# A change to a kernel

A Trainium2 kernel in raw Bass. Each change is traced through the code before it is run; then its result is given, and at the end why.

## The inputs

From the reference program:

~~~python
D_MODEL = 1024
BATCH = 1
SEQ = 256
DEPTH = 2
GLA_HEADS = 4
GLA_VW = D_MODEL // 2
GLA_DV = GLA_VW // GLA_HEADS
GLA_KW = GLA_VW // 2
GLA_DK = GLA_KW // GLA_HEADS
GLA_LORA = 16
GLA_TAU = 16.0
GLA_CHUNK = 64
RWKV_W = D_MODEL - GLA_VW
RWKV_HEAD = 64
RWKV_HEADS = RWKV_W // RWKV_HEAD
RWKV_W_LORA = 32
RWKV_A_LORA = 32
RWKV_G_LORA = 96
RWKV_LNX_EPS = 64e-5
ATT_HEADS = 8
ATT_HEAD = D_MODEL // ATT_HEADS
IDX_HEADS = 8
IDX_DIM = 64
TOPK_MAX = 256
Q_BLOCK = 128
ROPE_THETA = 10000.0
NEG = -1e30
PEER_HEADS = 8
PEER_DKEY = 128
PEER_NKEYS = 128
PEER_N_EXPERTS = PEER_NKEYS * PEER_NKEYS
PEER_TOPK = 16
PEER_TOKEN_BLOCK = 128
DN_ALPHA = (2 * DEPTH) ** 0.25
DN_BETA = (8 * DEPTH) ** -0.25
LN_EPS = 1e-5
N_EVEN = (DEPTH + 1) // 2
N_ODD = DEPTH // 2
GLA_SPLITS = (GLA_KW, GLA_KW, GLA_VW, GLA_VW, GLA_LORA)
RWKV_SPLITS = (RWKV_W, RWKV_W, RWKV_W, RWKV_W_LORA, RWKV_A_LORA, RWKV_G_LORA)
GLA_IN = sum(GLA_SPLITS)
RWKV_IN = sum(RWKV_SPLITS)
F32 = jnp.float32
def setup_inputs(seed=0):
    out = dict(first_inputs(seed))
    for name, value in second_inputs(seed + 1).items():
        if name != "x":
            out[name + "_2"] = value
    return out
def setup_inputs(seed=0):
    import zlib
    import numpy as np
    out = dict(_drawn_inputs(seed))
    spreads = {}
    factors = {'gla_a_b': 3.246,
     'rwkv_w2': 8.0,
     'rwkv_lnx_b': 2.705,
     'norm_mix_g_2': 3.392,
     'conv_b_2': 11.827,
     'conv_ln_g_2': 18.013,
     'conv_ln_b_2': 16.28,
     'hgrn_onorm_g_2': 8.0,
     'norm_xa_g_2': 8.0,
     'norm_mem_g_2': 7.655,
     'router_group_b_2': 64.0,
     'router_expert_b_2': 43.904,
     'final_norm_g_2': 7.858,
     'norm_ffn_g_2': 8.0,
     'router_group_w_2': 3.857,
     'router_expert_w_2': 3.713,
     'moe_w_gate_2': 3.492,
     'moe_w_up_2': 3.306,
     'moe_w_down_2': 3.3}
    for name, (base, spread) in spreads.items():
        noise = np.random.default_rng([zlib.crc32(name.encode()), seed]).standard_normal(out[name].shape)
        drawn = base * np.exp(spread * noise) if base else spread * noise
        out[name] = jnp.asarray(drawn.astype(out[name].dtype))
    for name, factor in factors.items():
        out[name] = (out[name] * factor).astype(out[name].dtype)
    return out
~~~

## The kernel

This version passes the check below. Parts that the changes do not touch are left out, as marked.

~~~python
from contextlib import ExitStack
import numpy as np
import concourse.bass as bass
from concourse import mybir
ALU = mybir.AluOpType
ACT = mybir.ActivationFunctionType
AXX = mybir.AxisListType.X
F32 = mybir.dt.float32
U32 = mybir.dt.uint32
I32 = mybir.dt.int32
F32R = mybir.dt.float32r
P = 128
# ... lines 13 to 26 left out
NKEYS = 128
# ... lines 28 to 32 left out
JC = 2
TG = 32
JG = 8
PEER_SLOTS = NKEYS // JC
# ... lines 37 to 62 left out
for _name, _n in [("ident", 128), ("iota", 128),
# ... lines 64 to 66 left out
                  ("causal", 512), ("ones", 128)]:
# ... lines 68 to 81 left out
def shape_constants():
# ... lines 83 to 88 left out
    put("ident", np.eye(P))
# ... lines 90 to 108 left out
    put("causal", m)
    put("ones", np.ones((P, P)))
    return c
def two_blocks(nc, x, mem, consts, cols, rows, small, subk, wfix, peer, moe, gtab, ctab, kvtab, out):
# ... lines 113 to 130 left out
    ps = nc.alloc_psum_tensor("ps", [P, 8, 512], F32)
# ... lines 132 to 146 left out
    def K(name, *shape):
        o, n = CONST[name]
        v = con[:, o:o + n]
        return v.rearrange("p (a b) -> p a b", a=shape[0]) if len(shape) == 2 else v
# ... lines 151 to 156 left out
    def bank(b, *shape):
        v = ps[:, b, :]
        n = 1
        for d in shape:
            n *= d
        v = v[:, 0:n] if shape else v
        if len(shape) == 2:
            return v.rearrange("p (a b) -> p a b", a=shape[0])
        if len(shape) == 3:
            return v.rearrange("p (a b c) -> p a b c", a=shape[0], b=shape[1])
        return v
# ... lines 168 to 174 left out
    ident = K("ident")
    sems = {}
    def S(name):
        if name not in sems:
            sems[name] = nc.alloc_semaphore(name)
        return sems[name]
    full = [S(f"slot{s}_loaded") for s in range(NSLOT)]
    used = {"gqk": ("ein_mm", 2), "gsm": ("ein_mm", 4), "gv": ("ein_mm", 6), "gg": ("ein_mm", 8),
            "rr": ("ein_mm", 10), "rk": ("ein_mm", 12), "rv": ("ein_mm", 14),
            "eo0": ("eo_mm", 1), "eo1": ("eo_mm", 2),
            "oqi": ("odd_tensor", 1), "okv": ("odd_tensor", 2), "oq0": ("odd_tensor", 3), "oq1": ("odd_tensor", 4),
            "oo0": ("odd_tensor", 14), "oo1": ("odd_tensor", 15),
            "co": ("yc_mm", 1), "ho": ("yr_mm", 2), "mo0": ("mo_mm", 1), "mo1": ("mo_mm", 2),
            "xq0": ("xa_mm", 2), "xq1": ("xa_mm", 4), "xk0": ("memory_mm", 6), "xk1": ("memory_mm", 8),
            "xv0": ("memory_mm", 10), "xv1": ("memory_mm", 12), "xo0": ("xo_mm", 1), "xo1": ("xo_mm", 2)}
    for n, name in enumerate(["w2a", "w2g", "w2q", "w2f", "w2i", "w2gr", "w2gc0", "w2gc1", "w2gq0", "w2gq1"]):
        used[name] = ("in2_mm", 2 * n + 2)
    for l in range(2):
        used |= {f"pq{l}0": ("pq_mm", 4 * l + 2), f"pq{l}1": ("pq_mm", 4 * l + 4)}
    at_seq = {n: name for name, n in SEQ.items() if name in FIX}
    before_peer, after_peer = (SEQ["pq01"], SEQ["pq11"]), (SEQ["oqi"], SEQ["w2a"])
    def chunk_wait(pe, n):
        pe.wait_ge(full[n % NSLOT], 16 * (n // NSLOT + 1))
    ROWS_T = {use: 4 * n for n, use in enumerate(
        ["xt0", "ct0", "xtp0", "xto", "oqt", "xtp1", "xt1", "mt", "xxt", "xft"])}
    EVEN_ACT = {step: n + 1 for n, step in enumerate(
        ["act_gz", "act_gz2", "gla_l", "gla_exp", "rw_small", "rw_sig", "rw_sig2", "rw_g", "rw_nrm", "rw_exp"])}
    EVEN_DVE = {step: n + 1 for n, step in enumerate(
        ["gla_z", "gla_b", "gla_qk", "rw_mix", "gla_state", "rw_free", "rw_sq", "rw_L", "rw_sq2", "rw_rk", "rw_tilde"])}
    ODD_PE = {"oin_mm": 1, "oi_mm": 5, "os_mm": 6, "ol_mm": 8, "opt_mm": 10, "oo_mm": 11, "oout_mm": 14}
    ODD_ACT = {"oin_ev": 1, "os_ev": 5, "oexp": 7}
    ODD_DVE = {"oi_rot": 1, "oi_ev": 2, "oq_rot": 3, "olog": 4, "op": 5, "opt_ev": 6, "oo_ev": 7}
    NORM = {key: n + 1 for n, key in enumerate(
        ["gla", "lnx", "ln0", "nm", "lnf0", "ln1", "lnf1", "n1", "lnc", "ho", "nx", "nf", "fn"])}
    dve_steps = [0]
    def link(ins):
# ... lines 211 to 216 stand in the diff
                for k in range(4):
                    c = (4 * q + k) * P
                    last = pe.transpose(ps[:, 2 * tt + q, k * P:(k + 1) * P], src[:, tt, c:c + P], ident)
                last.then_inc(S("rows_turned"), 1)
    def take_transposed(dve, dst, use, gain=None):
        for tt in range(TT):
            for q in range(2):
                g = 2 * tt + q
                dve.wait_ge(S("rows_turned"), ROWS_T[use] + g + 1)
                if gain is None:
                    dve.tensor_copy(dst[:, 4 * q:4 * q + 4, tt * P:(tt + 1) * P], bank(g, 4, P)).then_inc(S("rows_taken"), 1)
                else:
                    for k in range(4):
                        last = dve.tensor_scalar(dst[:, 4 * q + k, tt * P:(tt + 1) * P], ps[:, g, k * P:(k + 1) * P],
                                                 col(gain, 4 * q + k), None, ALU.mult)
                    last.then_inc(S("rows_taken"), 1)
    def pe_channels(pe, w, c0, n, rhs, b, o, kd=KD):
        for k in range(kd):
            last = pe.matmul(ps[0:n, b, o:o + T], w[:, k, c0:c0 + n], rhs[:, k, :], start=(k == 0), stop=(k == kd - 1))
        return last
    def pe_tokens(pe, w, c0, n, lhs, tt, b, kd=KD):
        for k in range(kd):
            last = pe.matmul(ps[:, b, 0:n], lhs[:, k, tt * P:(tt + 1) * P], w[:, k, c0:c0 + n],
                             start=(k == 0), stop=(k == kd - 1))
        return last
    def slot(name, cols_, kd=KD):
        return ring[:, SEQ[name] % NSLOT, 0:kd * cols_].rearrange("p (k n) -> p k n", k=kd)
    def layer_norm_rows(dve, key, n_parts, src, width, eps, tmp):
        for i in range(n_parts):
            for h in range(width // 512):
                link(dve.bn_stats(tmp[:, i, 6 * h:6 * h + 6], src(i)[:, 512 * h:512 * h + 512]))
            link(dve.bn_aggr(tmp[:, i, 12:14], tmp[:, i, 0:6 * (width // 512)]))
# ... lines 249 to 321 left out
    def even_tensor(pe):
# ... lines 323 to 364 left out
        for tt in range(TT):
            for i in range(2):
                o = (2 * tt + i) * P
                last = pe.transpose(ps[:, 5, o:o + P], gl_ko[:, i, tt * P:(tt + 1) * P], ident)
# ... lines 369 to 416 left out
        for tt in range(TT):
            for i in range(4):
                o = 8 * tt + 2 * i
                last = pe.matmul(ps[:, 0, o:o + 2], tmp_[:, i, tt * P:(tt + 1) * P], K("ind2"), start=True, stop=True)
        last.then_inc(mm, 1)
        pe.wait_ge(S("even_vector"), EVEN_DVE["rw_sq2"])
        for i in range(4):
            for tt in range(TT):
                o = (i % 2) * T + tt * P
                last = pe.matmul(ps[:, i // 2, o:o + P], kinv[:, 8 * tt + 2 * i:8 * tt + 2 * i + 2, :].rearrange("p h e -> p (h e)"),
                                 ident,
# ... lines 428 to 430 left out
        for tt in range(TT):
            for i in range(4):
                o = 8 * tt + 2 * i
                last = pe.matmul(ps[:, 2, o:o + 2], tmp_[:, i, tt * P:(tt + 1) * P], K("ind2"), start=True, stop=True)
# ... lines 435 to 443 left out
        for i in range(4):
# ... lines 445 to 449 left out
            for n, src in enumerate((at, bh, kh, v_)):
                for tt in range(TT):
                    o = (2 * (n % 2) + tt) * P
                    last = pe.transpose(ps[:, n // 2, o:o + P], src[:, i, tt * P:(tt + 1) * P], ident)
# ... lines 454 to 479 left out
            for p in range(2):
                for tt in range(TT):
                    o = (2 * p + tt) * P
                    last = pe.transpose(ps[:, 0, o:o + P], R[:, p, tt, :], ident)
# ... lines 484 to 509 left out
                for tt in range(TT):
                    o = (2 * p + tt) * 64
                    pe.matmul(ps[:, 2, o:o + 64], R[:, p, tt, :], Xnv[:, p, tt, :], start=True, stop=True)
                    last = pe.matmul(ps[64 * p:64 * p + 64, 7, tt * P:(tt + 1) * P], atok[:, tt, 64 * p:64 * p + 64],
                                     R[:, p, tt, :], start=True, stop=True)
            last.then_inc(mm, 1)
        mm, ev = S("ch_mm"), S("ch_ev")
        pe.wait_ge(S("rw_ev"), 64)
        pe.wait_ge(S("rw_ea"), 32)
        for c in range(NC64):
            q, tt = slice(64 * (c % 2), 64 * (c % 2) + 64), c // 2
            if c > 0:
                pe.wait_ge(ev, 2 * c)
                for h in range(8):
                    last = pe.matmul(ps[q, 0, 64 * h:64 * h + 64], AhT[:, h // 2, 64 * c:64 * c + 64],
                                     Spad[:, c, h, :], start=True, stop=True)
                last.then_inc(mm, 1)
            if c < NC64 - 1:
                pe.wait_ge(ev, 2 * c + 1)
                for i in range(4):
                    last = pe.matmul(ps[:, 1, i * P:(i + 1) * P], bhtok[q, tt, i * P:(i + 1) * P],
                                     Uu[q, tt, i * P:(i + 1) * P], start=True, stop=True)
                last.then_inc(mm, 1)
        pe.wait_ge(ev, 7)
        for tt in range(TT):
            for h in range(8):
                i, p = h // 2, h % 2
                pe.matmul(ps[:, 4 + tt, 64 * h:64 * h + 64], BR[:, i, (2 * p + tt) * P:(2 * p + tt + 1) * P],
                          Uu[:, tt, 64 * h:64 * h + 64], start=True, stop=False, skip_group_check=True)
                for c in range(2 * tt, 2 * tt + 2):
                    if c > 0:
                        q = 64 * (c % 2)
# ... lines 542 to 547 stand in the diff
        for h in range(2):
            name = f"eo{h}"
            chunk_wait(pe, SEQ[name])
            for tt in range(TT):
                last = pe_tokens(pe, slot(name, 512), 0, 512, catT, tt, 4 + 2 * h + tt)
            last.then_inc(S("eo_mm"), 1)
    def even_scalar(act):
        mm, ev = S("ein_mm"), S("ein_ev")
        act.wait_ge(mm, 1)
        act.copy(gqT, bank(0, 2, T)).then_inc(ev, 1)
        act.wait_ge(mm, 2)
        act.copy(gkT, bank(1, 2, T)).then_inc(ev, 1)
        act.wait_ge(S("even_clear"), 1)
        act.wait_ge(mm, 3)
        act.copy(galT[0:16, :], ps[0:16, 2, 0:T])
        act.copy(rsm[0:32, 0, 1:T + 1], ps[0:32, 2, T:2 * T]).then_inc(ev, 1)
        act.wait_ge(mm, 4)
        act.copy(rsm[0:32, 1, 1:T + 1], ps[0:32, 3, 0:T])
        act.copy(rsm[0:96, 2, 1:T + 1], ps[0:96, 3, T:2 * T]).then_inc(ev, 1)
        act.wait_ge(S("even_vector"), EVEN_DVE["gla_z"])
        act.activation(gl_l, gl_la, ACT.Abs).then_inc(S("even_scalar"), 1)
        act.wait_ge(S("even_scalar"), EVEN_ACT["act_gz"])
        act.activation(gl_l, gl_l, ACT.Exp, scale=-1.0).then_inc(S("even_scalar"), 1)
        act.wait_ge(S("even_scalar"), EVEN_ACT["act_gz2"])
        act.activation(gl_l, gl_l, ACT.Ln, bias=1.0).then_inc(S("even_scalar"), 1)
        for g in range(4, 6):
            act.wait_ge(mm, g + 1)
            act.copy(gv[:, g - 4, :], bank(g % 4)).then_inc(ev, 1)
        for g in range(6, 8):
            act.wait_ge(mm, g + 1)
            act.activation(gg[:, g - 6, :], bank(g % 4), ACT.Silu).then_inc(ev, 1)
        act.wait_ge(S("even_vector"), EVEN_DVE["gla_b"])
# ... lines 580 to 645 left out
    def even_vector(dve):
# ... lines 647 to 655 left out
        for i in range(2):
            for c in range(NC64):
                q = slice(c * C64, (c + 1) * C64)
                last = dve.tensor_tensor_scan(gl_b[:, i, q], K("ones")[:, 0:C64], gl_la[:, i, q], 0.0, ALU.mult, ALU.add)
# ... lines 660 to 672 left out
        for h2 in range(2):
            dve.wait_ge(mm, 2 + h2)
            dve.copy_predicated(AT[:, h2], over(K("incl64").bitcast(U32), 1, 4), bank(6 + h2, 4, P)).then_inc(ev, 1)
# ... lines 676 to 717 left out
        for i in range(4):
            for c in range(NC64):
                q = slice(c * C64, (c + 1) * C64)
                last = dve.tensor_tensor_scan(L_[:, i, q], K("ones")[:, 0:C64], ld_[:, i, q], 0.0, ALU.mult, ALU.add)
# ... lines 722 to 765 left out
        def mask(name, n=TT):
            return over(K(name), 1, n)
        for i in range(4):
# ... lines 769 to 777 left out
            dve.tensor_tensor(R4, Wd.rearrange("p a b t -> p (a b) t"), over(ident, 1, 4), ALU.add).then_inc(ev, 1)
# ... lines 779 to 901 left out
    def memory_turned(pe):
        pe.wait_ge(S("mem_normed"), 1)
        pe.wait_ge(S("h_gelu"), PEER_SLOTS)
        for tt in range(TT):
            for q in range(2):
                for k in range(4):
                    c = (4 * q + k) * P
                    last = pe.transpose(ps[:, 2 * tt + q, k * P:(k + 1) * P], memtok[:, tt, c:c + P], ident)
# ... lines 910 to 955 left out
        last.then_inc(S("mem_normed"), 1)
    def load_memory(pool):
        pool.wait_ge(S("h_mm"), JC * PEER_SLOTS)
        pool.dma_start(memtok, mem.rearrange("(a p) d -> p a d", p=P)).then_inc(S("mem_in"), 16)
    lnst2 = A(23680, TT, 16)
    GROUPS = T // 8
    SHARE = TG // 8
    BLOCK = JG // JC
    NB = 4
    EXP_AT, SLOTS_AT, GATES_FROM, GATES_TO = 23, 30, 32, 60
    MEMORY_AT = 20
    def groups_at(c):
        first, many = GATES_FROM, GATES_TO - GATES_FROM
        return [g for g in range(GROUPS) if first + g * many // GROUPS == c]
    half_full = [S(f"half{h}_loaded") for h in range(2 * NSLOT)]
    g_stored = [S(f"g_stored{q}") for q in range(2)]
    h_stored = [S(f"h_stored{q}") for q in range(2)]
    block_in = [S(f"block{q}_loaded") for q in range(2)]
    def three_passes(pe, dst, lhs, rhs, start, stop, **kw):
        (lh, ll), (rh, rl_) = lhs, rhs
        pe.matmul(dst, lh, rh, start=start, stop=False, **kw)
        pe.matmul(dst, lh, rl_, start=False, stop=False, **kw)
        return pe.matmul(dst, ll, rh, start=False, stop=stop, **kw)
    def half_slot(h):
        return ring[:, (3, 0, 1, 2)[h // 2], 2048 * (h % 2):2048 * (h % 2) + 2048]
    def u_loaded(l, c):
        return half_full[c % 4], 16 * (24 * l + c // 4 + 1)
    def v_loaded(l, c):
        h = c % 8
        return half_full[h], 16 * ((24 * l + 16 if h < 4 else 8 * l) + c // 8 + 1)
    def u_raw(c, j):
        return half_slot(c % 4)[:, j * D:(j + 1) * D].rearrange("p (k e) -> p k e", k=KD)
# ... lines 988 to 993 stand in the diff
        g = 0
        for name in (f"pq{l}0", f"pq{l}1"):
            chunk_wait(pe, SEQ[name])
            for h in range(2):
                for i in range(2):
                    last = pe_channels(pe, slot(name, 512), (2 * h + i) * P, P, xT, 4 + g, i * T)
                last.then_inc(S("pq_mm"), 1)
                g += 1
        pe.wait_ge(S("pq_ev"), 4 * l + 4)
        pe.wait_ge(S("subk_in"), 16 * l + 16)
        for tt in range(TT):
            for c in range(2):
                q = slice(64 * c, 64 * c + 64)
                for h4 in range(2):
                    for h in range(4):
                        last = pe.matmul(ps[:, 4 * tt + 2 * c + h4, h * P:(h + 1) * P],
                                         qTp[q, 4 * h4 + h, tt * P:(tt + 1) * P], skT[q, 4 * h4 + h, :],
                                         start=True, stop=True)
                    last.then_inc(S("psc_mm"), 1)
        hb, gb = PEER_SLOTS * l, GROUPS * l
        def experts_h(c):
            if c >= 2:
                pe.wait_ge(S("h_gelu"), hb + c - 1)
            for j in range(JC):
                m = JC * (hb + c) + j
                pe.wait_ge(S("w1_lo"), m + 1)
                for k in range(KD):
                    last = three_passes(pe, ps[:, c % 2, j * T:(j + 1) * T],
                                        (u_hi[m % NB][:, k, :], u_lo[m % NB][:, k, :]),
                                        (xT_hi[:, k, :], xT_lo[:, k, :]), k == 0, k == KD - 1)
                last.then_inc(S("h_mm"), 1)
        def turn_slots():
            pe.wait_ge(S("slots_ready"), 2 * l + 1)
            for n, src in enumerate((slotI, slotJ, slotG)):
                for tt in range(TT):
                    o = (2 * (n % 2) + tt) * P
                    last = pe.transpose(ps[:, 6 + n // 2, o:o + P], src[:, tt, :], ident)
# ... lines 1031 to 1040 left out
        def experts_y(c):
            pe.wait_ge(S("coef"), hb + c + 1)
            for j in range(JC):
                m = JC * (hb + c) + j
                pe.wait_ge(S("w2_lo"), m + 1)
                for tt in range(TT):
                    q = slice(tt * P, (tt + 1) * P)
                    for h in range(2):
                        d = slice(512 * h, 512 * h + 512)
                        last = three_passes(pe, bank(4 + 2 * tt + h), (coef_hi[c % 2][:, j, q], coef_lo[c % 2][:, j, q]),
                                            (v_hi[m % NB][:, d], v_lo[m % NB][:, d]),
                                            c == 0 and j == 0, c == PEER_SLOTS - 1 and j == JC - 1)
# ... lines 1053 to 1055 left out
        for c in range(PEER_SLOTS):
# ... lines 1057 to 1062 left out
        for c in range(PEER_SLOTS):
# ... lines 1064 to 1066 left out
    def peer_scalar(act, l):
        hb, gb = PEER_SLOTS * l, GROUPS * l
# ... lines 1069 to 1086 left out
        def gelu(c):
# ... lines 1088 to 1092 left out
            act.activation(h_out[q % 2][:, at:at + JC, :], bank(c % 2, JC, T), ACT.Gelu).then_inc(S("h_gelu"), 1)
            if c % BLOCK == BLOCK - 1:
                act.wait_ge(S("h_gelu"), hb + c + 1)
# ... lines 1096 to 1108 left out
        def split_v(c, j):
# ... lines 1110 to 1112 left out
            if c == 1:
                act.wait_ge(S("h_mm"), JC * (hb + PEER_SLOTS))
# ... lines 1115 to 1117 left out
        def round_coef(c):
            act.wait_ge(S("coef_full"), hb + c + 1)
            if c == 1:
                act.wait_ge(S("h_mm"), JC * (hb + PEER_SLOTS))
# ... lines 1122 to 1128 left out
        for c in range(PEER_SLOTS):
            if c + 2 < PEER_SLOTS:
                split_u(c + 2, 0)
            if c == PEER_SLOTS - 1:
# ... lines 1133 to 1136 left out
            if c + 2 < PEER_SLOTS:
# ... lines 1138 to 1143 left out
        for c in range(1, PEER_SLOTS):
# ... lines 1145 to 1152 left out
    def peer_vector(dve, l):
        hb, gb = PEER_SLOTS * l, GROUPS * l
# ... lines 1155 to 1213 left out
        for n in range(4):
            link(dve.tensor_tensor(oneh[n % 2], along((pa, pb)[n % 2][:, n // 2, :], TOPK),
                                   over(K("iota")[:, 0:TOPK], 1, P), ALU.is_equal))
# ... lines 1217 to 1234 left out
        def one_hots(g):
# ... lines 1236 to 1238 left out
            dve.tensor_tensor(ohJ[u], over(K("iota"), 1, 8), along(JT[:, t8], P), ALU.is_equal).then_inc(S("g_j"), 1)
            dve.tensor_tensor(ohI[u], over(K("iota"), 1, 8), along(IT[:, t8], P), ALU.is_equal)
            dve.wait_ge(S("g_j"), gb + g + 1)
            dve.tensor_tensor(ohJ[u], ohJ[u], along(GT[:, t8], P), ALU.mult).then_inc(S("g_onehot"), 1)
        for c in range(PEER_SLOTS):
            for g in groups_at(c):
                while done < min(c + 2, PEER_SLOTS):
                    residue_u()
                one_hots(g)
        while done < PEER_SLOTS:
# ... lines 1249 to 1266 left out
        for c in range(PEER_SLOTS):
# ... lines 1268 to 1275 left out
        dve.wait_ge(S("y_mm"), JC * PEER_SLOTS * (l + 1))
# ... lines 1277 to 1286 left out
    def load_peer(sp, l):
        hb, gb = PEER_SLOTS * l, GROUPS * l
# ... lines 1289 to 1296 left out
        def load_v(c):
            if c >= 8:
                sp.wait_ge(S("w2_lo"), JC * (hb + c - 7))
            elif c < 4:
                sp.wait_ge(S("w1_lo"), JC * (hb + PEER_SLOTS - 4 + c + 1))
# ... lines 1302 to 1304 left out
            else:
                sp.wait_ge(S("h_mm"), JC * (hb + PEER_SLOTS))
# ... lines 1307 to 1317 left out
            sp.dma_start(h_in[q].rearrange("p j t -> p (j t)"), htab[:, JG * T * b:JG * T * (b + 1)])\
              .then_inc(block_in[q], 16)
        for c in range(PEER_SLOTS):
            load_u(c)
        load_v(0)
        load_v(1)
        load_block(0)
        load_block(1)
        for c in range(2, 8):
            load_v(c)
        for c in range(PEER_SLOTS):
            if c + 8 < PEER_SLOTS:
                load_v(c + 8)
            if c % BLOCK == BLOCK - 1 and c // BLOCK + 2 < PEER_SLOTS // BLOCK:
                load_block(c // BLOCK + 2)
    def select_pool(pool, l):
        tv5 = tv.rearrange("p (a c h) k -> p a c h k", a=TT, c=2)
        for tt in range(TT):
            pool.wait_ge(S("keys_best"), TT * l + tt + 1)
            for h in range(8):
                last = pool.tensor_tensor(cand[:, tt, h, :].rearrange("p (a b) -> p a b", a=TOPK),
                                          along(tv5[:, tt, 0, h, :], TOPK), over(tv5[:, tt, 1, h, :], 1, TOPK), ALU.add)
            last.then_inc(S("sums"), 1)
    q_raw, qi_raw, kv_raw = A(0, TT, D), A(2048, TT, 512), A(3072, TT, 328)
    q_rot, rotA, rotB = A(3776, TT, D), A(5824, D), A(6848, D)
    qT, qi_rot, qiT = A(7872, 8, T), A(9920, TT, 512), A(10944, 4, T)
    k_rot, kT, ki_rot, kiT = A(11968, TT, P), A(12224, T), A(12480, TT, P), A(12736, T)
    wis = A(12992, TT, 8)
    relu_s = A(13008, TT * 8, T)
    score, selm, negm = A(17104, TT, T), A(17616, TT, T), A(18128, TT, T)
    logit, pT = A(3776, 8, T), A(5824, 2, 8 * P)
    m8, hmax, hsum = A(18640, TT, 8), A(18656, 8), A(18664, 8)
# ... lines 1350 to 1355 stand in the diff
        for n, (name, w) in enumerate((("oqi", 512), ("okv", 328), ("oq0", 512), ("oq1", 512))):
            chunk_wait(pe, SEQ[name])
            for tt in range(TT):
                last = pe_tokens(pe, slot(name, w), 0, w, xT, tt, 2 * ((n + 2) % 4) + tt)
            last.then_inc(S("odd_tensor"), 1)
        pe.wait_ge(S("odd_vector"), ODD_DVE["oi_rot"])
        for tt in range(TT):
            for i in range(4):
                o = (2 * (i % 2) + tt) * P
                last = pe.transpose(ps[:, 4 + i // 2, o:o + P], qi_rot[:, tt, i * P:(i + 1) * P], ident)
        for n, src in enumerate((k_rot, ki_rot)):
            for tt in range(TT):
                o = (2 * n + tt) * P
                last = pe.transpose(ps[:, 6, o:o + P], src[:, tt, :], ident)
        last.then_inc(S("odd_tensor"), 1)
        pe.wait_ge(S("odd_vector"), ODD_DVE["oi_ev"])
        pe.wait_ge(S("odd_scalar"), ODD_ACT["oin_ev"] + 3)
        for tt in range(TT):
            for p in range(2):
                q = slice(64 * p, 64 * p + 64)
                for i in range(4):
                    last = pe.matmul(ps[:, 4 * tt + 2 * p + i // 2, (i % 2) * T:(i % 2 + 1) * T],
                                     qiT[q, i, tt * P:(tt + 1) * P], kiT[q, :], start=True, stop=True)
            last.then_inc(S("odd_tensor"), 1)
        pe.wait_ge(S("odd_scalar"), ODD_ACT["os_ev"] + 1)
        pe.wait_ge(S("odd_vector"), ODD_DVE["oq_rot"])
        pe_transpose_tokens(pe, q_rot, "oqt")
        for g in range(4):
            memory_group(pe, g)
        pe.wait_ge(S("rows_taken"), ROWS_T["oqt"] + 4)
        def logits(tt):
            for h in range(8):
# ... lines 1388 to 1390 left out
        def turn_weights(tt):
            pe.wait_ge(S("odd_vector"), ODD_DVE["op"] + 4 * tt)
            for st in range(tt + 1):
                for h in range(8):
                    last = pe.transpose(ps[:, 2 * st + h // 4, (h % 4) * P:(h % 4 + 1) * P],
                                        logit[:, h, st * P:(st + 1) * P], ident)
# ... lines 1397 to 1449 left out
    def odd_vector(dve):
# ... lines 1451 to 1461 left out
        cosa, sina, cosi, sini = K("cosa", TT, 64), K("sina", TT, 64), K("cosi", TT, 32), K("sini", TT, 32)
# ... lines 1463 to 1469 left out
        link(dve.tensor_scalar(negm, K("causal", TT, T), -1.0, -NEG, ALU.add, ALU.mult))
# ... lines 1471 to 1489 left out
        link(dve.tensor_tensor(score, score, K("causal", TT, T), ALU.mult))
# ... lines 1491 to 1499 left out
        link(dve.scalar_tensor_tensor(selm, score, TAKEN / 2, K("causal", TT, T), ALU.is_le, ALU.mult))
# ... lines 1501 to 1533 left out
        link(dve.tensor_tensor(xtok[:, :, :], xtok[:, :, :], over(lnrow[:, 0, :], 1, TT), ALU.mult))
        link(dve.tensor_tensor(xtok[:, :, :], xtok[:, :, :], over(lnrow[:, 1, :], 1, TT), ALU.add))
        dve.sem_inc(S("x_ready"), 1)
    xn = lnrow
    gc, gr = A(0, TT, D), A(2048, TT, D)
    u_pad, aT, sgT, cT = A(4096, 4, T + 30), A(5240, 4, T), A(6264, 4, T), A(7288, 4, T)
    cu = A(5240, TT, 512)
    qs, f_, iv, gsil = A(8312, 4, T), A(9336, 4, T), A(10360, TT, 512), A(11384, TT, 512)
    lf, cum, kf, qd, kd = (A(12408 + 1024 * n, 4, T) for n in range(5))
    kdt = A(17528, TT, 512)
    dif = [A(18552 + 1024 * n, 4 * NC32, C32) for n in range(2)]
    qk = [A(20600 + 1024 * n, 4 * NC32, C32) for n in range(2)]
    ATm = A(20600, 4, TT, P)
    ucT = A(21624, 4, T)
    S32 = A(4096, NC32 - 1, 4, P)
    o_h, sq_h = A(18552, TT, 512), A(19576, TT, 512)
    ohT = A(12408, 4, T)
    reset = A(22648, T)
    dec32 = A(22904, 4, NC32)
    lbc = A(22936, 2, 4)
    rs2 = A(22944, 3, TT)
    ms2 = A(22952, 8)
    lnst4 = A(22960, TT, 16)
    mT = A(2048, KD, T)
    ROWS_AT, _r = {}, 0
    for _g, _n in enumerate((3, 3, 3, 4, 4, 5, 5, 5), 10):
        ROWS_AT[_g] = range(_r, _r + _n)
        _r += _n
    TAPS_FIRST = 19
    IN2 = ["w2a", "w2g", "w2q", "w2f", "w2i", "w2gr", "w2gc0", "w2gc1", "w2gq0", "w2gq1"]
    def load_second(pool):
        pool.wait_ge(S("cat_ready"), 1)
# ... lines 1566 to 1571 stand in the diff
        mm, ev = S("in2_mm"), S("in2_ev")
        g = 0
        def score_row(r):
            pe.wait_ge(S("hd"), r + 1)
            d = dif[r % 2].rearrange("p (a b) t -> p a (b t)", a=2)
            for b in range(2):
                last = pe.matmul(ps[:, 6 + b, :], K("spread")[:, 32 - r:160 - r], d[:, b, :],
                                 start=(r == 0), stop=(r == C32 - 1), skip_group_check=True)
            last.then_inc(S("hd_mm"), 1)
        for name in IN2:
            if name == IN2[-2]:
                for tt in range(TT):
                    for i in range(4):
                        last = pe.transpose(ps[:, 4 + tt, i * P:(i + 1) * P], cT[:, i, tt * P:(tt + 1) * P], ident)
                last.then_inc(S("cv_mm"), 1)
            chunk_wait(pe, SEQ[name])
            for h in range(2):
                if g >= 4:
                    pe.wait_ge(ev, g - 3)
                if g in ROWS_AT:
                    rows_here = ROWS_AT[g]
                    w = slot(name, 512)
                    for k in range(KD):
                        last = pe.matmul(ps[:, g % 4, :], xT[:, k, h * P:(h + 1) * P], w[:, k, :],
                                         start=(k == 0), stop=(k == KD - 1), skip_group_check=True)
                        if k == KD - 1:
                            last.then_inc(mm, 1)
                        n = len(rows_here)
                        for r in range(k * n // KD, (k + 1) * n // KD):
                            score_row(rows_here[r])
                    g += 1
                    continue
# ... lines 1604 to 1611 left out
        for tt in range(TT):
            for i in range(4):
                last = pe.transpose(ps[:, 4 + tt, i * P:(i + 1) * P], cu[:, tt, i * P:(i + 1) * P], ident)
# ... lines 1615 to 1617 left out
        for tt in range(TT):
            for h in range(4):
                last = pe.transpose(ps[:, 4 + tt, h * P:(h + 1) * P], kd[:, h, tt * P:(tt + 1) * P], ident)
        mm, ev = S("h2_mm"), S("h2_ev")
        last.then_inc(mm, 1)
        pe.wait_ge(ev, 2)
        pe.wait_ge(S("in2_ev"), 20)
        for c in range(NC32 - 1):
            q, tt = slice(32 * (c % 4), 32 * (c % 4) + 32), c // 4
            for h in range(4):
                last = pe.matmul(ps[:, c, h * P:(h + 1) * P], kdt[q, tt, h * P:(h + 1) * P], iv[q, tt, h * P:(h + 1) * P],
                                 start=True, stop=True)
            last.then_inc(mm, 1)
        pe.wait_ge(ev, 2 + NC32 - 1)
        for tt in range(TT):
            for h in range(4):
                last = pe.matmul(ps[:, 6 + tt, h * P:(h + 1) * P], ATm[:, h, tt, :], iv[:, tt, h * P:(h + 1) * P],
                                 start=True, stop=False, skip_group_check=True)
                for c in range(4 * tt, 4 * tt + 4):
                    if c > 0:
                        q = 32 * (c % 4)
                        last = pe.matmul(ps[q:q + 32, 6 + tt, h * P:(h + 1) * P], qd[:, h, c * C32:(c + 1) * C32],
                                         S32[:, c - 1, h, :], start=False, stop=True, skip_group_check=True)
            last.then_inc(mm, 1)
        chunk_wait(pe, SEQ["co"])
        for tt in range(TT):
            for h in range(2):
                last = pe_tokens(pe, slot("co", D, 4)[:, :, 512 * h:512 * h + 512], 0, 512, ucT, tt, 2 * tt + h, 4)
        last.then_inc(S("yc_mm"), 1)
        pe.wait_ge(S("h_out"), 1)
        for tt in range(TT):
            for h in range(4):
                last = pe.transpose(ps[:, 4 + tt, h * P:(h + 1) * P], o_h[:, tt, h * P:(h + 1) * P], ident)
        last.then_inc(S("yr_mm"), 1)
        pe.wait_ge(S("h_out"), 2)
        chunk_wait(pe, SEQ["ho"])
        for tt in range(TT):
            for h in range(2):
                last = pe_tokens(pe, slot("ho", D, 4)[:, :, 512 * h:512 * h + 512], 0, 512, ohT, tt, 4 + 2 * tt + h, 4)
        last.then_inc(S("yr_mm"), 1)
        pe.wait_ge(S("merged"), 1)
        pe_transpose_tokens(pe, gc, "mt")
        pe.wait_ge(S("rows_taken"), ROWS_T["mt"] + 4)
        for h in range(2):
            chunk_wait(pe, SEQ[f"mo{h}"])
            for tt in range(TT):
                last = pe_tokens(pe, slot(f"mo{h}", 512), 0, 512, mT, tt, 4 + 2 * h + tt)
            last.then_inc(S("mo_mm"), 1)
    def mix2_scalar(act):
        act.wait_ge(S("variance"), NORM["n1"])
        act.activation(rs2[:, 0, :], rs2[:, 0, :], ACT.Sqrt).then_inc(S("deviation"), 1)
        act.wait_ge(S("lb_in"), 1)
        act.activation(lbc[:, 0, :], lbc[:, 0, :], ACT.Sigmoid).then_inc(S("lb_sig"), 1)
        dsts = {"w2a": (aT, ACT.Copy), "w2g": (sgT, ACT.Sigmoid), "w2q": (qs, ACT.Silu), "w2f": (f_, ACT.Sigmoid),
                "w2i": (iv, ACT.Copy), "w2gr": (gsil, ACT.Copy), "w2gc0": (gc, ACT.Copy), "w2gc1": (gc, ACT.Copy),
                "w2gq0": (gr, ACT.Copy), "w2gq1": (gr, ACT.Copy)}
        g = 0
        for name in IN2:
            dst, fn = dsts[name]
            for h in range(2):
                if g == min(ROWS_AT):
                    act.wait_ge(S("h_cum"), 1)
                    act.activation(qd, cum, ACT.Exp)
                    act.activation(kd, kd, ACT.Exp)
                    act.activation(dec32, cum.rearrange("p h (c t) -> p h c t", t=C32)[:, :, :, C32 - 1], ACT.Exp)\
                       .then_inc(S("h_exp"), 1)
                for r in ROWS_AT.get(g, ()):
                    act.wait_ge(S("hd_dif"), r + 1)
                    act.activation(dif[r % 2][:, :, r:], dif[r % 2][:, :, r:], ACT.Exp).then_inc(S("hd_exp"), 1)
                act.wait_ge(S("in2_mm"), g + 1)
                if name in ("w2a", "w2g", "w2q", "w2f"):
                    o, i_ = dst[:, 2 * h:2 * h + 2, :], bank(g % 4, 2, T)
                elif dst is iv or dst is gsil:
                    o, i_ = dst[:, h, :], bank(g % 4)
# ... lines 1692 to 1717 left out
    def mix2_vector(dve):
# ... lines 1719 to 1797 left out
        for b in range(2):
            last = dve.tensor_tensor(ATm[:, 2 * b:2 * b + 2].rearrange("p h a t -> p (h a) t"), bank(6 + b, 4, P),
                                     over(K("incl32"), 1, 4), ALU.mult)
# ... lines 1801 to 1823 left out
            last = dve.tensor_copy(ohT[:, :, tt * P:(tt + 1) * P], bank(4 + tt, 4, P))
        last.then_inc(S("h_out"), 1)
        dve.wait_ge(S("yc_mm"), 1)
        for b in range(4):
            o = gc[:, b // 2, 512 * (b % 2):512 * (b % 2) + 512]
            last = dve.tensor_tensor(o, o, bank(b), ALU.mult)
        link(last)
        dve.wait_ge(S("yr_mm"), 2)
        for b in range(4):
            o = gr[:, b // 2, 512 * (b % 2):512 * (b % 2) + 512]
            last = dve.tensor_tensor(o, o, bank(4 + b), ALU.mult)
        link(last)
        link(dve.tensor_tensor(gc, gc, gr, ALU.add))
        dve.sem_inc(S("merged"), 1)
        take_transposed(dve, mT, "mt")
        add_to_x(dve, S("mo_mm"))
        dve.sem_inc(S("x_ready"), 1)
    def add_to_x(dve, done, counts=(1, 2)):
        for h in range(2):
            dve.wait_ge(done, counts[h])
            for tt in range(TT):
                xs = xtok[:, tt, 512 * h:512 * h + 512]
                last = dve.tensor_tensor(xs, xs, bank(4 + 2 * h + tt), ALU.add)
        link(last)
    kxT, vx, qxT = A(4096, KD, T), A(6144, TT, D), A(8192, KD, T)
    sx, pxT, oxT = A(10240, 8, T), A(12288, TT, 4, T), A(14336, KD, T)
    sqx = A(16384, TT, D)
    rsx = A(18432, TT)
    hx, hy = A(18440, 8), A(18448, 8)
    def load_memory_kv(pool):
        pool.wait_ge(S("kv_stored"), 32)
        pool.wait_ge(S("x_ready"), 5)
# ... lines 1856 to 1861 stand in the diff
        pe.wait_ge(S("rows_taken"), ROWS_T["xxt"] + 4)
        g = 0
        for name in ("xq0", "xq1"):
            chunk_wait(pe, SEQ[name])
            for h in range(2):
                for i in range(2):
                    last = pe_channels(pe, slot(name, 512), (2 * h + i) * P, P, xT, 4 + g, i * T)
                last.then_inc(mm, 1)
                g += 1
        pe.wait_ge(S("kv_in"), 32)
        pe.wait_ge(ev, 4)
        for tt in range(TT):
            for h in range(4):
                for e in range(2):
                    last = pe.matmul(ps[:, 2 * tt + h // 2, (h % 2) * T:(h % 2 + 1) * T],
                                     qxT[:, 2 * h + e, tt * P:(tt + 1) * P], kxT[:, 2 * h + e, :],
                                     start=(e == 0), stop=(e == 1))
        last.then_inc(mm, 1)
        pe.wait_ge(S("xp"), 1)
        for tt in range(TT):
            for st in range(TT):
                for h in range(4):
                    last = pe.transpose(ps[:, 4 + 2 * tt + st, h * P:(h + 1) * P],
                                        sx[:, 4 * tt + h, st * P:(st + 1) * P], ident)
        last.then_inc(mm, 1)
        pe.wait_ge(S("xp"), 2)
        for h in range(4):
            for e in range(2):
                for st in range(TT):
                    last = pe.matmul(ps[:, h, e * T:(e + 1) * T], vx[:, st, h * T + e * P:h * T + (e + 1) * P],
                                     pxT[:, st, h, :], start=(st == 0), stop=(st == TT - 1))
        last.then_inc(mm, 1)
# ... lines 1894 to 1947 left out
    both = A(R_AT + 392, TT, 32)
    cnt, upto, before, over_, nth = (A(R_AT + 456 + 32 * n, 32) for n in range(5))
# ... lines 1950 to 1956 left out
    extra, late, hit = A(R_AT + 1028, 32), A(R_AT + 1060, TT, 32), A(R_AT + 1124, TT, 32)
    rsm2 = A(R_AT + 1188, 2, TT)
    x_hi_b = xT_r[:, 0:1024].rearrange("p (k c) -> p k c", k=KD)
    x_lo_b = xT_r[:, 1024:2048].rearrange("p (k c) -> p k c", k=KD)
    to_sorted = xT_r[:, 0:1024].rearrange("p (a c) -> p a c", a=TT)
    iota512, before_me = smallw[:, 0:512], smallw[:, 512:640]
    m_sg, m_hid = smallw[:, 0:512], smallw[:, 512:1024]
    h_hi, h_lo = smallw_r[:, 1024:1536], smallw_r[:, 1536:2048]
    m_out = lnrow[:, 1, :]
    sqm = A(4608, TT, D)
    fo = A(8704, TT, D)
    y_rows = [A(1024 * n, D) for n in range(4)]
    CHUNKS = [("gate", 0), ("up", 0)]
    for _b in range(1, BLOCKS):
        CHUNKS += [("gate", _b), ("up", _b), ("down", _b - 1)]
    CHUNKS.append(("down", BLOCKS - 1))
    CHUNK_NO = {chunk: n for n, chunk in enumerate(CHUNKS)}
    UNITS = []
    for _b in range(BLOCKS):
        UNITS += [(_kind, _b, _i) for _i in range(4) for _kind in ("gate", "up")]
        if _b > 0:
            UNITS += [("down", _b - 1, _i) for _i in range(4)]
    UNITS += [("down", BLOCKS - 1, _i) for _i in range(4)]
    UNIT_NO = {unit: n for n, unit in enumerate(UNITS)}
    def moe_full(kind, b):
        n = SEQ["moe"] + CHUNK_NO[kind, b]
        return full[n % NSLOT], 16 * (n // NSLOT + 1)
    def unit_raw(m):
        kind, b, i = UNITS[m]
        return ring[:, (SEQ["moe"] + CHUNK_NO[kind, b]) % NSLOT, 1024 * i:1024 * i + 1024]
    def first_done(b):
        return UNIT_NO["up", b, 3] + 1
# ... lines 1989 to 1994 stand in the diff
        for tt in range(TT):
            w = sw("router").rearrange("p (k n) -> p k n", k=KD)
            for k in range(KD):
                last = pe.matmul(ps[:, 4, 64 * tt:64 * tt + 36], xT[:, k, tt * P:(tt + 1) * P], w[:, k, :],
                                 start=(k == 0), stop=(k == KD - 1))
        last.then_inc(S("rt_mm"), 1)
        pe.wait_ge(S("rt_picked"), 1)
        pe.matmul(ps[:, 5, 0:32], before_me, both[:, 0, :], start=True, stop=True)
        pe.matmul(ps[:, 5, 32:64], before_me, both[:, 1, :], start=True, stop=False)
        pe.matmul(ps[:, 5, 32:64], K("ones"), both[:, 0, :], start=False, stop=True)
        pe.matmul(ps[:, 5, 64:96], K("ones"), both[:, 0, :], start=True, stop=False)
        pe.matmul(ps[:, 5, 64:96], K("ones"), both[:, 1, :], start=False, stop=True).then_inc(S("rt_mm"), 1)
        pe.wait_ge(S("xn_lo"), 1)
        pe.wait_ge(S("to_sorted"), 1)
        for k in range(KD):
            if k >= 6:
                pe.wait_ge(S("xs_lo"), k - 5)
            b = (0, 1, 2, 3, 6, 7, 0, 1)[k]
            for n, part in enumerate((xn_hi, xn_lo)):
                for tt in range(TT):
                    last = pe.matmul(bank(b), part[:, tt, k * P:(k + 1) * P], to_sorted[:, tt, :],
                                     start=(n == 0 and tt == 0), stop=(n == 1 and tt == 1))
            last.then_inc(S("xs_mm"), 1)
        def hidden(b, i):
            for n, kind in enumerate(("gate", "up")):
                m = UNIT_NO[kind, b, i]
                pe.wait_ge(S("mo_lo"), m + 1)
                for j in range(2):
                    k, c = 2 * i + j, slice(512 * j, 512 * j + 512)
                    last = three_passes(pe, bank(2 * n + b % 2), (x_hi_b[:, k, :], x_lo_b[:, k, :]),
                                        (w_hi[m % NUNIT][:, c], w_lo[m % NUNIT][:, c]), k == 0, k == KD - 1)
                last.then_inc(S("mo_used"), 1)
        def turn_hidden(b):
            pe.wait_ge(S("mo_hid"), b + 1)
            for i in range(4):
                last = pe.transpose(ps[:, 4, i * P:(i + 1) * P], m_hid[:, i * P:(i + 1) * P], ident)
# ... lines 2031 to 2131 left out
    def moe_vector(dve):
# ... lines 2133 to 2137 left out
        for c in range(4):
            last = dve.tensor_scalar(iota512[:, c * P:(c + 1) * P], K("iota"), float(c * P), None, ALU.add)
        link(last)
        link(dve.tensor_scalar(before_me, K("causal")[:, 0:P], -1.0, 1.0, ALU.mult, ALU.add))
# ... lines 2142 to 2156 left out
        io4 = over(K("iota")[:, 0:4], 1, TT)
# ... lines 2158 to 2170 left out
        for n in range(2):
            last = dve.tensor_tensor(pick[n], over(K("iota")[:, 0:8], 1, TT), along(i8f[:, :, n], 8), ALU.is_equal)
# ... lines 2173 to 2180 left out
        ones32, iota32 = K("ones")[:, 0:32], K("iota")[:, 0:32]
# ... lines 2182 to 2318 left out
    def load_fixed(sp, first, last):
        for n in range(first, last):
            peer_done = [l for l in range(2) if 0 <= n - after_peer[l] < NSLOT]
            for l in peer_done:
                sp.wait_ge(S("w2_lo"), JC * (PEER_SLOTS * l + PEER_SLOTS - 6 + 2 * (n - after_peer[l])))
# ... lines 2324 to 2329 left out
    with block_ctx as block:
        @block.sync
        def _(sp):
# ... lines 2333 to 2340 left out
        def _(pool):
# ... lines 2342 to 2356 left out
        def _(act):
# ... lines 2358 to 2366 left out
        def _(pe):
# ... lines 2368 to 2375 left out
        def _(dve):
# ... lines 2377 to 2383 left out
def kernel(**inputs):
# ... lines 2385 to 2402 left out
    colpack = np.concatenate([cols(colp[k], n) for k, (_, n) in COLS.items()], axis=1)
# ... lines 2404 to 2435 left out
    peer = np.empty((2, PEER_SLOTS, P, SLOT), np.float32)
    u = g["peer_u"].reshape(2, NKEYS, PEER_SLOTS, JC, KD, P)
    peer[..., :SLOT // 2] = u.transpose(0, 2, 5, 3, 4, 1).reshape(2, PEER_SLOTS, P, SLOT // 2)
    v = g["peer_v"].reshape(2, NKEYS, PEER_SLOTS, JC, D)
    peer[..., SLOT // 2:] = v.transpose(0, 2, 1, 3, 4).reshape(2, PEER_SLOTS, P, SLOT // 2)
# ... lines 2441 to 2446 left out
    arrays = {"x": g["x"][0], "mem": g["mem_2"][0], "consts": shape_constants(),
              "cols": np.ascontiguousarray(colpack), "rows": np.ascontiguousarray(rowpack),
              "small": small, "subk": np.ascontiguousarray(subk), "wfix": wfix,
              "peer": peer.reshape(2 * PEER_SLOTS, P, SLOT), "moe": moe.reshape(NEXP * 3, P, SLOT)}
# ... lines 2451 to 2459 left out
~~~

## The check

Each version is built for the chip and then run in the instruction-level simulator with its race detector on. The run must end, and the outputs must be finite and agree with the reference within bounds. A version can fail by a data race, a semaphore race, a deadlock, NaN or inf, wrong values, a read of memory that it has not written, or a refusal by the build. The simulator fills memory that was never written with NaN and refuses most reads of bytes that still belong to an earlier tile.

## Change 1, to the kernel above

~~~diff
--- before.py
+++ after.py
@@ -211,6 +211,9 @@
         dve_steps[0] += 1
         ins.then_inc(S("dve_step"), 1)
         nc.vector.wait_ge(S("dve_step"), dve_steps[0])
+    def pe_busy(pe, n):
+        for _ in range(n):
+            pe.matmul(bank(0), ident, K("causal"), start=True, stop=True)
     def pe_transpose_tokens(pe, src, use):
         for tt in range(TT):
             for q in range(2):
@@ -542,6 +545,7 @@
                         last = pe.matmul(ps[q:q + 64, 4 + tt, 64 * h:64 * h + 64], rt[:, i, 64 * c:64 * c + 64],
                                          Spad[:, c, h, :], start=False, stop=True, skip_group_check=True)
             last.then_inc(mm, 1)
+        pe_busy(pe, 12)
         pe.wait_ge(S("cat_ready"), 1)
         pe_transpose_tokens(pe, cat, "ct0")
         pe.wait_ge(S("rows_taken"), ROWS_T["ct0"] + 4)
@@ -988,6 +992,7 @@
     def v_raw(c, j):
         return half_slot(c % 8)[:, j * D:(j + 1) * D]
     def peer_tensor(pe, l):
+        pe_busy(pe, 10)
         pe.wait_ge(S("x_ready"), 2 * l + 1)
         pe_transpose_tokens(pe, xtok, f"xtp{l}")
         pe.wait_ge(S("rows_taken"), ROWS_T[f"xtp{l}"] + 4)
@@ -1350,6 +1355,8 @@
     oT = A(0, 8, T)
     lnst3 = A(18672, TT, 16)
     def odd_tensor(pe):
+        pe.wait_ge(S("h_gelu"), PEER_SLOTS)
+        pe_busy(pe, 11)
         pe.wait_ge(S("x_ready"), 2)
         pe_transpose_tokens(pe, xtok, "xto")
         pe.wait_ge(S("rows_taken"), ROWS_T["xto"] + 4)
@@ -1566,6 +1573,8 @@
         o = ROWS["cln_g"][0]
         pool.dma_start(rowS[:, 0:1188], rows[0:1, o:o + 1188].to_broadcast([P, 1188])).then_inc(S("rows2_in"), 16)
     def mix2_tensor(pe):
+        pe.wait_ge(S("h_gelu"), 2 * PEER_SLOTS)
+        pe_busy(pe, 22)
         pe.wait_ge(S("n1"), 1)
         pe_transpose_tokens(pe, xn, "xt1")
         pe.wait_ge(S("rows_taken"), ROWS_T["xt1"] + 4)
@@ -1856,6 +1865,7 @@
         pool.dma_start(kxT, kvtab[0].rearrange("p (k t) -> p k t", k=KD)).then_inc(S("kv_in"), 16)
         pool.dma_start(vx, kvtab[1].rearrange("p (a d) -> p a d", a=TT)).then_inc(S("kv_in"), 16)
     def xa_tensor(pe):
+        pe_busy(pe, 8)
         pe.wait_ge(S("nx"), 1)
         mm, ev = S("xa_mm"), S("xa_ev")
         pe_transpose_tokens(pe, xn, "xxt")
@@ -1989,6 +1999,7 @@
     def down_done(b):
         return UNIT_NO["down", b, 3] + 1
     def moe_tensor(pe):
+        pe_busy(pe, 8)
         pe.wait_ge(S("nf"), 1)
         pe_transpose_tokens(pe, xn, "xft")
         pe.wait_ge(S("rows_taken"), ROWS_T["xft"] + 4)
~~~

### Trace

1. Hunks in order.
 - `pe_busy(pe, n)`: n matmuls, out `bank(0)` ([128, 512] F32, PSUM bank 0, all quadrants), stationary `ident` [128,128], moving `K("causal")` [128,512], start and stop both True, no semaphore.
 - even_tensor: 12 of them after the `ps[.., 4 + tt, ..]` group, before the `cat_ready` wait.
 - peer_tensor: 10 before the `x_ready` wait, for l = 0 and 1.
 - odd_tensor: a wait `h_gelu >= PEER_SLOTS` (64), then 11.
 - mix2_tensor: a wait `h_gelu >= 128`, then 22.
 - xa_tensor: 8 before the `nx` wait.
 - moe_tensor: 8 before the `nf` wait.

2. Operands. `("causal", 512)` gives `K("causal")` as a [128,512] view; `ident` is 128 columns. Both are F32 const columns in SBUF; output 512 fp32 is exactly one 2 KiB bank. `bank(0)` with no shape returns `ps[:, 0, :]`. The shapes are legal. The consts must be loaded before first use; by even_tensor's end many transposes with `ident` have run, and one load of `con` would cover causal. `causal` is only read by the printed DVE lines, so no write races with it.

3. What each call needs: every earlier reader of bank 0 on ACT or DVE has finished, with PE having waited for it, and every pending reader of earlier PE data in bank 0 as well.

4. Even site. The last bank 0 writer is the chunk loop: for c = 1..3, `ps[q, 0, 64*h..]` then inc `ch_mm`. With NC64 = 4, its reader increments `ch_ev`. At c=1: wait ev >= 2, bank 0 written, then `ev >= 3`, bank 1. c=2: ev >= 4, 5. c=3: ev >= 6, bank 0, inc. Then `pe.wait_ge(ev, 7)`: increment 7 is the Uu evacuation of c=3, the last bank 0 read. Bank 0 is free by then. Other bank 0 uses earlier (rw_ev 64, rw_ea 32) were waited on before the loop. Closed. Following write: `pe_transpose_tokens(pe, cat, "ct0")` writes banks 0..3 after the busy matmuls in PE order, with start flags; transposes and matmuls complete in order on this engine, as the Trainium skill's TensorE page states.

5. peer_tensor l=0. Before it: eo matmuls into banks 4..7; bank 0 last held the "ct0" transposes, taken by DVE, with `pe.wait_ge(S("rows_taken"), ROWS_T["ct0"] + 4)` printed. Bank 0 has no pending reader. Closed.

6. odd_tensor. After peer_tensor 0, bank 0 is used by `experts_h(c)`: `ps[:, c % 2, ..]`, even c to bank 0, read by the Gelu that increments `h_gelu`. c = 62 is the last even one; it gives h_gelu 63. The new wait at 64 covers c = 62 and 63. Can h_gelu reach 64 with PE there? All h matmuls are issued before, so no cycle. `experts_y` uses banks 4..7. Does memory work touch bank 0? `memory_turned` writes `ps[:, 2 * tt + q]`, banks 0..3, after `h_gelu >= PEER_SLOTS`. Where is it called? The call lines are left out. `MEMORY_AT = 20` suggests a position inside the second c loop of peer_tensor(0); its transposed banks are evacuated by some unseen reader.

7. Question: could that reader still be reading bank 0 when the 11 matmuls start? In the old code `pe_transpose_tokens(pe, xtok, "xto")` also wrote banks 0..3, but after `x_ready >= 2`, raised by DVE after its peer work. If the taker is DVE inside peer_vector, x_ready covered it; the new wait before the 11 matmuls is only on h_gelu. `mt`/`xxt` naming in ROWS_T holds no memory key, so the take has its own semaphore. `memory_group(pe, g)` for g 0..3 sits inside odd_tensor after "oqt", reading memT. With memory turned at step 40 of 64 y steps, PE later waits `coef` up to hb + 64 in `experts_y`, and `coef` is produced by ACT and DVE in order after step 40's work; `coef_full` comes from DVE. So the evacuation at a slot near 40 precedes the coefficients of later slots on the same in-order queue. That ordering is plausible, the deciding lines being left out.

8. peer_tensor l=1. Before it: odd_tensor's end, `oout_mm`. `ODD_PE` shows ol_mm 8, opt 10, oo 11, oout 14. `turn_weights` writes `ps[:, 2 * st + h // 4]`, banks 0..3, evacuated by `opt_ev`. oo_mm has an evacuation `oo_ev`, on which oout must wait. The oout pair ends in banks 4..7. Memory groups g 4..7 may follow in the left-out range, `memory_mm` up to 12; their banks are unseen. The bank 0 readers before oout are on the chain that feeds oo.

9. mix2_tensor. Wait h_gelu >= 128: covers c = 62 of layer 1 on bank 0. y steps use 4..7. Peer 1 turns use 6, 7. Closed.

10. xa_tensor. Before: mo matmuls in 4..7; bank 0 last held "mt" transposes, with wait `ROWS_T["mt"] + 4` on rows_taken. Closed. Before that "co" bank 0 was read before `merged`.

11. moe_tensor. Bank 0 last use in xa: `ps[:, h, ...]` for h 0..3, then evacuated to oxT, needed by the xo matmuls, which must wait for that evacuation; `add_to_x` banks are 4..7. Closed on the same dependency.

12. Values: bank 0 data written by the busy matmuls is read by nobody, since each next writer overwrites with start. Counts of semaphores are unaltered; h_gelu is waited at exact totals 64 and 128, and ACT reaches both without PE's later work.

13. Forecast: pass. The riskiest access is odd_tensor's bank 0 write against the Gelu reads, closed by `pe.wait_ge(S("h_gelu"), PEER_SLOTS)`; the memory evacuation remains the residual doubt.

Verdict before the run: it passes the check (chance of passing: 82 in 100).

### Result

The version passed the check. It also gave the right result on a Trainium2 chip.

## Why change 1 passed

A near version failed with a data race:

~~~text
PsumBankConflict: PSUM bank conflict (core 0): PE WRITE(ps) and the earlier DVE READ(ps) both use PSUM bank 0, partitions 0-31, and nothing orders them: the earlier instruction is DVE instruction #2234 and engine PE is only synchronized with DVE instructions through #2233.
Prior Instruction I-25738 : DVE TensorTensor wait:S[yc_mm]>=1 out=[dt.float32@arena_set:[[23800, 128], [1, 512]]] in=[dt.float32@arena_set:[[23800, 128], [1, 512]], dt.float32@ps_set:[[4096, 128], [1, 512]]] op=AluOpType.mult 
[cut]
~~~

From that version to this one:

~~~diff
--- before.py
+++ after.py
@@ -1665,5 +1665,4 @@
                 last = pe_tokens(pe, slot("ho", D, 4)[:, :, 512 * h:512 * h + 512], 0, 512, ohT, tt, 4 + 2 * tt + h, 4)
         last.then_inc(S("yr_mm"), 1)
-        pe_busy(pe, 3)
         pe.wait_ge(S("merged"), 1)
         pe_transpose_tokens(pe, gc, "mt")
~~~

`pe_busy` writes `bank(0)` with `start=True, stop=True` and no semaphore; its data is harmless, since nobody reads it and each next writer overwrites with start. It is safe only where PE has already waited for every earlier reader of bank 0.

The near version's extra `pe_busy(pe, 3)` stood before `pe.wait_ge(S("merged"), 1)`. PE's last printed wait on DVE there is `h_out` at 2. The DVE code raises that just before `dve.wait_ge(S("yc_mm"), 1)` and the multiply by `bank(b)`, whose b = 0 trip reads bank 0. That fits DVE #2234 with PE synchronized through #2233. The message as shown does not name the PE line, but between the `h_out` wait and the `merged` wait the "ho" matmuls write banks 4 to 7, so the busy matmuls, the only line that differs, are the writers. `merged` is raised only after that multiply.

The nearest call in this version, in `xa_tensor`, comes after the `merged` wait and after `pe.wait_ge(S("rows_taken"), ROWS_T["mt"] + 4)`, so the multiply and the copies of the "mt" transposes are both finished. In `odd_tensor` the explicit `h_gelu` wait at 64 covers the last Gelu read of bank 0 in layer 0.

The deciding rule is on the PSUM page of the Trainium skill: two engines may not touch one bank and quadrant at once. The message applies it. The near version on a chip: not run.

The trace in hindsight. The forecast was right. Step 10 decided it: it notes that "co" bank 0 was read before `merged` and that `ROWS_T["mt"] + 4` covers the later copies; the "co" read is the one that the near version raced. 

Step 6's recount holds: c = 62 raises `h_gelu` to 63 and c = 63 to 64. It leaves out that the `psc_mm` scores also use bank 0, at tt, c and h4 all 0, earlier in the layer.

Steps 7, 8 and 11 rested on left-out lines: who evacuates the turned memory, the banks of later memory groups, and the copy into `oxT`. "`coef_full` comes from DVE" is a guess. The simulator pass shows no race it can detect at those places, without showing which unseen line closes them.

To carry over. When filler matmuls into a fixed PSUM bank are added, find the last reader of that bank on the other engines and check that PE has waited for that very read before the filler, not merely before the next useful write.
